# A change to a kernel

A Trainium2 kernel in Tile. Each change is traced through the code before it is run; then its result is given, and at the end why.

## The reference

~~~python
import jax, jax.numpy as jnp
from jax import lax
import numpy as np
D_MODEL = 2048
BATCH = 1
SEQ = 512
DEPTH = 2
CHUNK = 64
D_MIX = D_MODEL
D_GLA = D_MIX // 2
D_ATT = D_MIX - D_GLA
GLA_HEADS = 4
GLA_DK = D_GLA // 2 // GLA_HEADS
GLA_DV = D_GLA // GLA_HEADS
GLA_KW = GLA_HEADS * GLA_DK
GLA_GATE_RANK = 16
GLA_TAU = 16.0
ATT_HEADS = 8
ATT_HD = D_ATT // ATT_HEADS
LEFT_CHUNKS = 8
BAND = (LEFT_CHUNKS + 1) * CHUNK
REL_CLIP = 128
N_REL = 2 * REL_CLIP + 1
EPS = 1e-6
SPLIT_SIZES = (GLA_KW, GLA_KW, D_GLA, D_GLA, GLA_GATE_RANK, D_ATT, D_ATT, D_ATT, D_ATT)
D_IN = GLA_KW * 2 + D_GLA * 2 + GLA_GATE_RANK + D_ATT * 4
kernel_name = "hymba_gla_chunkattn_sandwich"
def rmsnorm(x, g):
    xf = x.astype(jnp.float32)
    y = xf * lax.rsqrt(jnp.mean(xf * xf, axis=-1, keepdims=True) + EPS) * g.astype(jnp.float32)
    return y.astype(x.dtype)
def split_columns(z):
    points = []
    acc = 0
    for s in SPLIT_SIZES[:-1]:
        acc += s
        points.append(acc)
    return jnp.split(z, points, axis=-1)
def gla_chunk_causal(q, k, v, log_a):
    out_dtype = v.dtype
    B, S, H, DK = q.shape
    DV = v.shape[-1]
    nc = S // CHUNK
    qf = q.astype(jnp.float32).reshape(B, nc, CHUNK, H, DK) * (DK ** -0.5)
    kf = k.astype(jnp.float32).reshape(B, nc, CHUNK, H, DK)
    vf = v.astype(jnp.float32).reshape(B, nc, CHUNK, H, DV)
    L = jnp.cumsum(log_a.astype(jnp.float32).reshape(B, nc, CHUNK, H, DK), axis=2)
    L_end = L[:, :, -1]
    k_dec = kf * jnp.exp(L_end[:, :, None] - L)
    U = jnp.einsum('bnchk,bnchv->bnhkv', k_dec, vf)
    A = jnp.exp(L_end)
    def step(state, inp):
        a, u = inp
        new = a[..., None] * state + u
        return new, new
    init = jnp.zeros((B, H, DK, DV), jnp.float32)
    _, states = lax.scan(step, init, (jnp.swapaxes(A, 0, 1), jnp.swapaxes(U, 0, 1)))
    states = jnp.swapaxes(states, 0, 1)
    o = jnp.einsum('bnchk,bnhkv->bnchv', qf, states)
    return o.reshape(B, S, H, DV).astype(out_dtype)
def chunk_band_attention(q, k, v, rel_bias):
    B, S, H, D = q.shape
    nc = S // CHUNK
    qc = q.reshape(B, nc, CHUNK, H, D)
    pad = ((0, 0), (LEFT_CHUNKS * CHUNK, 0), (0, 0), (0, 0))
    kp = jnp.pad(k, pad).reshape(B, nc + LEFT_CHUNKS, CHUNK, H, D)
    vp = jnp.pad(v, pad).reshape(B, nc + LEFT_CHUNKS, CHUNK, H, D)
    band_idx = jnp.arange(nc)[:, None] + jnp.arange(LEFT_CHUNKS + 1)[None, :]
    kb = kp[:, band_idx].reshape(B, nc, BAND, H, D)
    vb = vp[:, band_idx].reshape(B, nc, BAND, H, D)
    scores = jnp.einsum('bnqhd,bnkhd->bnhqk', qc, kb,
                        preferred_element_type=jnp.float32) * (D ** -0.5)
    qi = jnp.arange(CHUNK)[:, None] + LEFT_CHUNKS * CHUNK
    kj = jnp.arange(BAND)[None, :]
    rel = jnp.clip(qi - kj, -REL_CLIP, REL_CLIP) + REL_CLIP
    bias = rel_bias.astype(jnp.float32)[:, rel]
    key_chunk = band_idx - LEFT_CHUNKS
    valid = jnp.repeat(key_chunk >= 0, CHUNK, axis=1)
    scores = jnp.where(valid[None, :, None, None, :], scores + bias[None, None], -jnp.inf)
    p = jax.nn.softmax(scores, axis=-1).astype(v.dtype)
    o = jnp.einsum('bnhqk,bnkhd->bnqhd', p, vb)
    return o.reshape(B, S, H, D)
def hybrid_layer(x, w_in, w_out, g_pre, g_post, w_alpha, b_alpha, g_gla, g_att, rel_bias):
    B, S, _ = x.shape
    h = rmsnorm(x, g_pre)
    z = h @ w_in
    gq, gk, gv, gg, ga, aq, ak, av, ag = split_columns(z)
    log_a = jax.nn.log_sigmoid((ga @ w_alpha + b_alpha).astype(jnp.float32)) / GLA_TAU
    o_gla = gla_chunk_causal(gq.reshape(B, S, GLA_HEADS, GLA_DK),
                             gk.reshape(B, S, GLA_HEADS, GLA_DK),
                             gv.reshape(B, S, GLA_HEADS, GLA_DV),
                             log_a.reshape(B, S, GLA_HEADS, GLA_DK))
    o_gla = rmsnorm(o_gla, g_gla.reshape(GLA_HEADS, GLA_DV)).reshape(B, S, D_GLA)
    o_gla = o_gla * jax.nn.silu(gg)
    o_att = chunk_band_attention(aq.reshape(B, S, ATT_HEADS, ATT_HD),
                                 ak.reshape(B, S, ATT_HEADS, ATT_HD),
                                 av.reshape(B, S, ATT_HEADS, ATT_HD), rel_bias)
    o_att = rmsnorm(o_att, g_att.reshape(ATT_HEADS, ATT_HD)).reshape(B, S, D_ATT)
    o_att = o_att * jax.nn.silu(ag)
    y = jnp.concatenate([o_gla, o_att], axis=-1) @ w_out
    return x + rmsnorm(y, g_post)
def setup_inputs(seed: int = 0) -> dict:
    key = jax.random.key(seed)
    ks = jax.random.split(key, 10)
    x = jax.random.normal(ks[0], (BATCH, SEQ, D_MODEL), jnp.float32)
    w_in = jax.random.normal(ks[1], (DEPTH, D_MODEL, D_IN), jnp.float32) * (D_MODEL ** -0.5)
    w_out = jax.random.normal(ks[2], (DEPTH, D_MIX, D_MODEL), jnp.float32) * (D_MIX ** -0.5)
    g_pre = 1.0 + 0.02 * jax.random.normal(ks[3], (DEPTH, D_MODEL), jnp.float32)
    g_post = 1.0 + 0.02 * jax.random.normal(ks[4], (DEPTH, D_MODEL), jnp.float32)
    w_alpha = jax.random.normal(ks[5], (DEPTH, GLA_GATE_RANK, GLA_KW), jnp.float32) * (GLA_GATE_RANK ** -0.5)
    b_alpha = 0.1 * jax.random.normal(ks[6], (DEPTH, GLA_KW), jnp.float32)
    g_gla = 1.0 + 0.02 * jax.random.normal(ks[7], (DEPTH, D_GLA), jnp.float32)
    g_att = 1.0 + 0.02 * jax.random.normal(ks[8], (DEPTH, D_ATT), jnp.float32)
    rel_bias = 0.1 * jax.random.normal(ks[9], (DEPTH, ATT_HEADS, N_REL), jnp.float32)
    return {"x": x, "w_in": w_in, "w_out": w_out, "g_pre": g_pre, "g_post": g_post,
            "w_alpha": w_alpha, "b_alpha": b_alpha, "g_gla": g_gla, "g_att": g_att,
            "rel_bias": rel_bias}
def reference(x, w_in, w_out, g_pre, g_post, w_alpha, b_alpha, g_gla, g_att, rel_bias):
    h = x
    for l in range(DEPTH):
        h = hybrid_layer(h, w_in[l], w_out[l], g_pre[l], g_post[l], w_alpha[l], b_alpha[l],
                         g_gla[l], g_att[l], rel_bias[l])
    return h
_drawn_inputs = setup_inputs
def setup_inputs(seed=0):
    import zlib
    import numpy as np
    out = dict(_drawn_inputs(seed))
    spreads = {}
    factors = {}
    for name, (base, spread) in spreads.items():
        noise = np.random.default_rng([zlib.crc32(name.encode()), seed]).standard_normal(out[name].shape)
        drawn = base * np.exp(spread * noise) if base else spread * noise
        out[name] = __import__('jax').numpy.asarray(drawn.astype(out[name].dtype))
    for name, factor in factors.items():
        out[name] = (out[name] * factor).astype(out[name].dtype)
    return out
~~~

## The kernel

This version passes the check below. Parts that the changes do not touch are left out, as marked.

~~~python
# ... lines 1 to 4 stand in the diff
from concourse._compat import with_exitstack
F32 = mybir.dt.float32
F32R = mybir.dt.float32r
BF16 = mybir.dt.bfloat16
AF = mybir.ActivationFunctionType
ALU = mybir.AluOpType
PSUM = bass.MemoryType.PSUM
DRAM = bass.MemoryType.DRAM
P = 128
L = 2
S = 512
D = 2048
W = 512
NT = S // P
KT = D // P
NCH = KT // 2
NB_IN = 14
NB = NB_IN + D // W
# ... lines 23 to 34 stand in the diff
    g_cols: bass.AP,
    g_post: bass.AP,
    rel: bass.AP,
    consts: bass.AP,
    out: bass.AP,
):
    nc = tc.nc
    cpool = ctx.enter_context(tc.tile_pool(name="cpool", bufs=1))
    slots = ctx.enter_context(tc.tile_pool(name="slots", bufs=1))
    ring = ctx.enter_context(tc.tile_pool(name="ring", bufs=4))
    tmp = ctx.enter_context(tc.tile_pool(name="tmp", bufs=8))
    small = ctx.enter_context(tc.tile_pool(name="small", bufs=6))
# ... lines 47 to 49 left out
    def act_table(name):
        tc.keep_in_program_order(nc.scalar.preload_act_table_set(name))
    act_table("silu_and_others")
    serial = [0]
    def nm(s):
        serial[0] += 1
        return f"{s}_{serial[0]}"
    def slot(tag, shape, dtype=F32):
        return slots.tile([P] + shape, dtype, tag=tag, name=nm(tag))
    def rtile(tag, shape=(2, W), dtype=F32, bufs=4):
        return ring.tile([P] + list(shape), dtype, tag=tag, name=nm(tag), bufs=bufs)
    def t2(shape=(512,), dtype=F32):
        return tmp.tile([P] + list(shape), dtype, tag="t2", name=nm("t2"))
    def ev():
        return tmp.tile([P, 512], F32, tag="ev", name=nm("ev"), bufs=6)
    def sgt(shape):
        return tmp.tile([P] + shape, F32, tag="sg", name=nm("sg"), bufs=2)
    def sm(cols, tag="sm", bufs=None):
        return small.tile([P, cols], F32, tag=tag, name=nm(tag), **({"bufs": bufs} if bufs else {}))
    def aux():
        return ps_ax.tile([P, 512], F32, tag="ax", name=nm("ax"))
    def dram(shape, name):
        return dpool.tile(shape, F32, tag=name, name=name)
    x_mid = dram([S, D], "x_mid")
    sg_d = [[dram([S, 1024], f"sg{l}{h}") for h in range(2)] for l in range(L)]
    sa_d = [{(n, c): dram([P, 1024], f"{n}{l}{c}") for n in ("S1", "S2", "S3", "S4", "A22") for c in range(4)} for l in range(L)]
    so_d = [{(n, c): dram([P, 1024], f"o{n}{l}{c}") for n in ("S1", "S2", "S3", "S4") for c in range(4)} for l in range(L)]
    oa_d = [{(h, c): dram([P, 1024], f"oa{l}{h}{c}") for h in range(2) for c in range(4)} for l in range(L)]
# ... lines 78 to 83 stand in the diff
        nc.scalar.copy(hi, src)
        nc.vector.tensor_tensor(out=lo, in0=src, in1=hi.bitcast(F32), op=ALU.subtract)
    def split_scaled(hi, lo, src, scale):
        nc.scalar.activation(hi, src, AF.Copy, scale=scale)
        nc.vector.scalar_tensor_tensor(
            out=lo, in0=src, scalar=scale, in1=hi.bitcast(F32), op0=ALU.mult, op1=ALU.subtract
        )
    gcol = cpool.tile([P, L * 2 * KT], F32, tag="gcol", name="gcol")
# ... lines 92 to 97 left out
    CO = (0, 4, 1, 5, 2, 6, 3, 7)
    OO = (5, 4, 7, 6, 2, 3, 0, 1)
    PAIRS = ((GG0, GG1), (AV0, AV1), (QK01, QK23), (QK45, QK67), (GK, GQ), (GV0, GV1))
    W23 = (NB_IN + 2, NB_IN + 3)
    FIRST = (
        [("P1", c) for c in range(4)] + [("P5", c) for c in range(4)]
        + [("P6", 0), ("P3", 0), ("P6", 1), ("P3", 1), ("P6", 2), ("P6", 3), ("P3", 2), ("P3", 3)]
    )
# ... lines 106 to 125 stand in the diff
                p["r", c] = self.fetch(rtile("raw"), b1, top)
            elif k == "P6":
                p["r", c] = self.fetch(rtile("raw"), b1, bottom)
            elif k == "P7" and end:
                p["r", c] = self.fetch(rtile("raw"), b1, top)
                p["r2", c] = self.fetch(rtile("raw"), b1, bottom)
            elif k == "P7":
                p["r", c] = self.fetch(rtile("raw"), b0, top)
            elif k == "P2":
# ... lines 135 to 137 left out
                self.a = rtile("sa", (2, 512), F32R)
                nc.sync.dma_start(flat(self.a), src)
        def high(self):
# ... lines 141 to 153 left out
            self.wh = rtile("wh", dtype=F32R)
            last_cast[0] = nc.scalar.copy(self.wh, src).ins
        def low(self):
            self.wl = rtile("wl", dtype=F32R, bufs=3)
            nc.vector.tensor_tensor(out=self.wl, in0=self.src, in1=self.wh.bitcast(F32), op=ALU.subtract)
            if self.kind == "P2":
                h = self.pair["H", self.c]
# ... lines 161 to 168 stand in the diff
            stream += [Job(l, k, c, b0, b1, pr) for k, c in PROD]
        for b in (NB_IN, NB_IN + 1):
            stream += [Job(l, "std", c, b) for c in OO]
        pr = {}
        stream += [Job(l, k, c, *W23, pr) for k, c in PROD_END]
    done = {"load": 0, "high": 0, "low": 0}
    cursor = [0]
    def prepare(what, n):
        while done[what] < min(n, len(stream)):
            getattr(stream[done[what]], what)()
            done[what] += 1
# ... lines 180 to 191 left out
    tasks = []
# ... lines 193 to 207 left out
    def until(cond):
        while not cond():
            assert tasks or delayed
            pump(1)
# ... lines 212 to 215 left out
        def __init__(self, rate, skip=0):
# ... lines 217 to 224 left out
    def std_gemm(l, blk, outs, chunks, operand, evac, rate=0.0, skip=0, lag=0):
        pss = {o: ps_mm.tile([P, W], F32, tag="mm", name=nm("mm")) for o in outs}
        pace = Pace(rate, skip)
        outs, n = list(outs), len(chunks)
        order = [(i, o) for i in range(n - lag) for o in outs]
        order += [(i, o) for o in outs for i in range(n - lag, n)]
        jobs = {}
        for i, o in order:
            c = chunks[i]
            if i not in jobs:
                jobs[i] = take(l, blk, "std", c)
            job = jobs[i]
            a = operand(o // 2, c)
            for kk in range(2):
                t = slice(kk * 256 + (o % 2) * P, kk * 256 + (o % 2 + 1) * P)
                ops = ((0, job.wh), (0, job.wl), (1, job.wh))
                for m, (part, rhs) in enumerate(ops):
                    nc.tensor.matmul(
                        pss[o], a[:, part, t], rhs[:, kk, :],
                        start=(i == 0 and kk == 0 and m == 0),
                        stop=(i == n - 1 and kk == 1 and m == 2),
                    )
            if o == outs[-1] and (i < n - lag or i == n - 1):
                ahead()
            if i == n - 1:
                evac(o, pss[o])
# ... lines 251 to 257 stand in the diff
        target = {"P1": "X", "P5": "Y", "P6": "X", "P3": "Y", "P7": "X", "P2": "Y", "P4": "X"}
        starts = ["P1", "P5", "P2"]
        if end:
            target.update(P2="Z", P4="Y")
            starts.append("P4")
        prod = PROD_END if end else PROD
        pace = Pace(rate, skip)
        keep = {}
        def copies(name, src):
# ... lines 267 to 288 stand in the diff
            a = job.a if job.a is not None else A[{"P1": (0, 0, c), "P2": (1, 0, c), "P4": (1, 1, c)}[k]]
            out_ps = acc[target[k]]
            fresh = k in starts and c == 0
            for kk in range(2):
                if feature_major:
                    for ft in range(4):
                        f = slice(ft * P, (ft + 1) * P)
                        tok = slice(kk * 256, (kk + 1) * 256)
                        dst = out_ps[ft // 2][:, (ft % 2) * 256 : (ft % 2 + 1) * 256]
# ... lines 298 to 304 left out
                else:
                    for t in ts:
                        tok = slice(kk * 256 + t * P, kk * 256 + (t + 1) * P)
# ... lines 308 to 345 left out
    def settled(src, comb):
        if comb is None:
            return src
        z = t2()
        comb(z)
        return z
# ... lines 352 to 357 left out
    def square_sum(out_ss, pieces):
        n = len(pieces)
        ss = sm(5)
        nc.gpsimd.memset(ss[:, n : n + 1], EPS)
        for i, a in enumerate(pieces):
            j = t2((a.shape[-1],), BF16)
            nc.scalar.activation(j, a, AF.Square, scale=D ** -0.5, accum_out=ss[:, i : i + 1])
        nc.vector.tensor_reduce(out=out_ss, in_=ss[:, : n + 1], axis=mybir.AxisListType.X, op=ALU.add)
    A21 = ("g8", "g11", "g0", "g1")
    KEEP = ("g14", "g15", "g2", "g3")
# ... lines 368 to 407 stand in the diff
                for j in range(2):
                    nc.tensor.transpose(
# ... lines 410 to 436 stand in the diff
            op = slot(tags[stage[0] % 4], [2, 512], F32R)
            stage[0] += 1
            with tc.issue_after(last_cast[0]):
                split(op[:, 0, :], op[:, 1, :], src)
            nc.gpsimd.dma_start(dst[name, c], flat(op))
        for c in range(4):
# ... lines 443 to 456 left out
    def token_sums(l):
        return make_sums(sa_d[l], STAGE, lambda c: (full[0, c][:, 0, :], full[0, c][:, 1, :], full[1, c][:, 0, :], full[1, c][:, 1, :]))
    def output_sums(l):
        def parts(c):
            tiles = [t2() for _ in range(4)]
            for half in range(2):
                nc.sync.dma_start(
                    tiles[2 * half].rearrange("p (k n) -> p k n", k=2),
                    of_att[l][c][:, :, half * 256 : (half + 1) * 256],
                )
                nc.sync.dma_start(tiles[2 * half + 1], of_gla[l][half, c])
            return tiles
# ... lines 469 to 477 stand in the diff
    for i in range(10):
        nc.tensor.matmul(ps_w, warm[:, 0:P], warm, start=True, stop=True)
    nc.gpsimd.memset(mhalf, -0.5)
    nc.vector.tensor_copy(later, cst[:, P : 2 * P])
    fg_weights = {}
    def load_forget_gate(l):
        wga = [slot(tag, [n, 96], F32R) for tag, n in (("g6", 10), ("g7", 6))]
        wga_f = t2((KT, 16))
        nc.sync.dma_start(wga_f, w_ga[l].rearrange("p (k r) -> p k r", k=KT))
        raw = slot("g12", [2, 512])
# ... lines 488 to 490 left out
        wal, gaT = fac[0:98, 0, :], fac[0:98, 1, :]
        yield
        for k0, tl in ((0, wga[0]), (10, wga[1])):
            n = tl.shape[1]
            parts = tl.rearrange("p k (g c r) -> p k g c r", g=3, c=2)
            for g in range(3):
                split(parts[:, :, g, 0, :], parts[:, :, g, 1, :], wga_f[:, k0 : k0 + n, :])
            yield
        nc.scalar.copy(wal, raw[0:98, 0, :])
        nc.vector.tensor_tensor(
            out=wal[64:97, :], in0=raw[64:97, 0, :], in1=wal[64:97, :].bitcast(F32), op=ALU.subtract
# ... lines 502 to 526 stand in the diff
            for half in range(2):
                for k in range(2 * KT):
                    kt, i = k // 2, k % 2
                    op = A[kt // 8, half, (kt // 2) % 4]
                    nc.tensor.matmul(
                        ps[0:96, half * 256 : (half + 1) * 256], wga[kt // 10][:, kt % 10, :],
                        op[:, i, (kt % 2) * 256 : (kt % 2 + 1) * 256],
                        start=(k == 0), stop=(k == 2 * KT - 1),
# ... lines 535 to 541 stand in the diff
            )
            nc.gpsimd.dma_start(fac_d[l][0:98], flat(fac)[0:98])
            yield
        def forget_gate_decay():
            fac = slot("g8", [2, 512], F32R)
            nc.sync.dma_start(flat(fac)[0:98], fac_d[l][0:98])
            wal, gaT = fac[0:98, 0, :], fac[0:98, 1, :]
# ... lines 549 to 588 left out
            fgate["done"] = True
            yield
        def operand_in(half, ch):
            key = (ch // 4, half, ch % 4)
            if key not in fresh:
                until(lambda: key in A)
# ... lines 595 to 604 stand in the diff
        act_table("natural_log_exp_and_others")
        av = {}
        AVT = {1: ("g0", "g1"), 0: ("g2", "g3")}
        def av_consume(j, h, t, src, comb):
            if (j, h) not in av:
# ... lines 610 to 616 stand in the diff
        biases = {}
        HEADS = (2, 3, 0, 1, 6, 7, 4, 5)
        def load_bias(n):
            if n >= 8:
                return
# ... lines 622 to 629 stand in the diff
        class Head:
            def __init__(self, hd, qk, s):
                self.hd = hd
                self.qh, self.ql, self.kh, self.kl = (z[:, s, :] for z in qk)
                self.lsum, self.ss = sm(4), sm(4)
                self.prob, self.pt = {}, {}
                self.ps_o = None
            def scores(self, i):
                lk = (i + 1) * P
                n = max(lk, 256)
                t = slice(i * P, (i + 1) * P)
                ps = aux()
                nc.tensor.matmul(ps[:, :n], self.qh[:, t], self.kh[:, :n], start=True, stop=False)
# ... lines 643 to 652 stand in the diff
                    self.el = sm(4)
                    nc.vector.scalar_tensor_tensor(
                        out=self.el, in0=self.lsum, scalar=EPS, in1=self.lsum, op0=ALU.mult, op1=ALU.mult
                    )
                    load_bias(HEADS.index(self.hd) + 2)
            def trans(self, i):
                lk = (i + 1) * P
                ps = aux()
# ... lines 661 to 667 left out
            def mix(self, i):
                hd = self.hd
# ... lines 670 to 684 left out
            def gate(self):
                v, cf = sm(4), sm(4)
                nc.vector.tensor_tensor(out=v, in0=self.ss, in1=self.el, op=ALU.add)
                rsqrt(cf, v)
                for i in range(NT):
                    dst = self.sg[:, i, :]
                    nc.vector.scalar_tensor_tensor(
                        out=dst, in0=self.ps_o[:, i * P : (i + 1) * P], scalar=cf[:, i : i + 1], in1=dst,
                        op0=ALU.mult, op1=ALU.mult,
                    )
            def turn(self):
                c, kk = self.hd // 2, self.hd % 2
                if kk == 0:
                    turned[c] = [slot(tag, [2, 512], F32R) for tag in ("g16", "g17")]
                ps = aux()
                for t in range(NT):
                    nc.tensor.transpose(ps[:, t * P : (t + 1) * P], self.sg[:, t, :], ident)
                kt = 8 + self.hd
# ... lines 703 to 742 left out
        def qk_consume(p):
            sets = {}
            def f(j, h, b, src, comb):
                if j not in sets:
                    if (p, j) == (1, 0):
                        until(lambda: 2 in heads_done)
                    sets[j] = [slot(tag, [2, 512], F32R) for tag in QKT[p, j]]
                z = settled(src, comb).rearrange("p (f n) -> p f n", f=2)
# ... lines 751 to 766 stand in the diff
        def transpose_q(t, z):
            yield
            ps = aux()
            for f in range(4):
                nc.tensor.transpose(ps[:, f * P : (f + 1) * P], z[:, f * P : (f + 1) * P], ident)
            for i in range(2):
# ... lines 773 to 777 left out
        def kq_consume(j, h, t, src, comb):
            if j:
                if not gqT:
                    until(lambda: 6 in heads_done)
                    gqT.extend(slot(tag, [2, 512]) for tag in ("g12", "g13"))
                tasks.insert(0, transpose_q(2 * h + t, settled(src, comb)))
                return
            if not kdh:
# ... lines 786 to 794 stand in the diff
        og = {}
        class Unit:
            def __init__(self, h, p, gvh, gvl, prev):
                self.h, self.p, self.gvh, self.gvl = h, p, gvh, gvl
                self.st = slot(f"g{9 + p}", [4, 256])
                self.prev = prev.st[:, 3, :] if p else None
            def outer(self):
# ... lines 802 to 805 left out
                for tt in range(2):
                    ops = []
                    for cc in range(2):
                        r = slice(cc * 64, (cc + 1) * 64)
                        kh, kl = kdh[p][r, tt, hk], kdl[p][r, tt, hk]
# ... lines 811 to 818 left out
            def states(self):
                h, p = self.h, self.p
                tag = "sg" if (2 * h + p) % 2 else "bias"
                self.sg = tmp.tile([P, 2, 256], F32, tag=tag, name=nm(tag), bufs=2)
# ... lines 823 to 860 left out
            def gate(self):
                for tt in range(2):
                    nc.vector.scalar_tensor_tensor(
                        out=self.sg[:, tt, :], in0=self.ps_o[:, tt * 256 : (tt + 1) * 256],
                        scalar=self.r[:, tt : tt + 1], in1=self.sg[:, tt, :], op0=ALU.mult, op1=ALU.mult,
                    )
            def turn(self):
# ... lines 868 to 880 left out
                for f in range(2):
                    kt = 2 * h + f
                    nc.scalar.activation(
                        full_o[:, f * 256 : (f + 1) * 256], ps[:, f * 256 : (f + 1) * 256], AF.Copy,
                        scale=gcol[:, l * 2 * KT + KT + kt : l * 2 * KT + KT + kt + 1],
# ... lines 886 to 918 left out
        gvh, gvl = {}, {}
# ... lines 920 to 922 left out
        def fetch_operands(k, c):
            passed.add((k, c))
            for i in range(4):
                if ("P1", 3) in passed and 2 * i in heads_done and (0, i) not in op_att:
                    op_att[0, i] = slot(f"a11{i}", [2, 512], F32R)
                    nc.sync.dma_start(flat(op_att[0, i]), oa_d[l][0, i])
            if k == "P4":
                i = OO[c] - 4
                op_att[1, i] = rtile("sa", (2, 512), F32R)
                nc.sync.dma_start(flat(op_att[1, i]), oa_d[l][1, i])
        def gv_consume(j, h, t, src, comb):
            if (j, h) not in gvh:
# ... lines 935 to 941 stand in the diff
        A.clear()
        def operand_out(half, ch):
            if ch >= 4:
                return op_att[half, ch - 4]
            until(lambda: (half, ch) in og)
            return og[half, ch]
# ... lines 948 to 971 left out
        def finish_token(t, xs):
# ... lines 973 to 976 left out
            end = last and t == NT - 1
            step = 512 if end else xs[0].shape[-1]
            for i in range(D // step):
                h, o = i * step // 1024, i * step % 1024
                xt, yt = piece(xs, i * step, step), ys[t, h][:, o : o + step]
# ... lines 982 to 997 left out
        std_gemm(l, NB_IN, range(NT), OO, operand_out, out_evac(0), rate=1.7, lag=1)
# ... lines 999 to 1007 left out
        def w_consume(j, h, t, src, comb):
            o = 2 * h + t
            z = t2()
            comb(z)
            project(o, 2 + j, z, gains[j])
            if (j, h, t) == (0, 0, 1):
                for i in range(8):
                    del A[i // 4, 0, i % 4]
                tasks.append(finish(0, xs0))
# ... lines 1017 to 1023 stand in the diff
        if not last:
            tasks.append(finish(1, xs1))
    for l in range(L):
        layer(l)
    drain()
_OUTS = [((S, D), "float32")]
def kernel(**inputs):
    import numpy as np
    import concourse.bacc as _bacc
    from concourse.bass_utils import run_bass_kernel_spmd as _run
    inp = {k: np.asarray(v) for k, v in inputs.items()}
# ... lines 1035 to 1043 left out
    wb = np.stack(blocks, axis=1)
    wb = wb.reshape(L, NB, NCH, 2, P, W).transpose(0, 1, 2, 4, 3, 5).reshape(L, NB, NCH, P, 2 * W)
    w_ga = w_in[:, :, ga : ga + 16].reshape(L, KT, P, 16).transpose(0, 2, 1, 3).reshape(L, P, KT * 16)
    wal = np.concatenate([inp["w_alpha"]] * 6 + [inp["b_alpha"][:, None, :]] * 2, axis=1)
    go = np.concatenate([inp["g_gla"], inp["g_att"]], axis=1)
    gcols = np.concatenate([inp["g_pre"].reshape(L, KT, P), go.reshape(L, KT, P)], axis=1)
    gcols = gcols.transpose(2, 0, 1).reshape(P, L * 2 * KT)
    rb = inp["rel_bias"]
    ext = np.concatenate([np.repeat(rb[:, :, -1:], 384, axis=2), rb[:, :, 255:0:-1], rb[:, :, 0:1]], axis=2)
    rel = np.broadcast_to(ext[:, :, None, :], ext.shape[:2] + (P, 640))
    i = np.arange(P)
    same = (i[:, None] // 64) == (i[None, :] // 64)
# ... lines 1056 to 1063 stand in the diff
    arrays, args = {}, []
    for name, a in arrays_in.items():
        a = np.ascontiguousarray(a)
        arrays[f"in_{name}_dram"] = a
        args.append(nc.dram_tensor(f"in_{name}_dram", a.shape, mybir.dt.from_np(a.dtype), kind="ExternalInput").ap())
    for i, (shape, dtype) in enumerate(_OUTS):
        args.append(nc.dram_tensor(f"out_{i}_dram", shape, mybir.dt.from_np(np.dtype(dtype)), kind="ExternalOutput").ap())
# ... lines 1071 to 1074 left out
~~~

## The check

Each version is built for the chip and then run in the instruction-level simulator with its race detector on. The run must end, and the outputs must be finite and agree with the reference within bounds. A version can fail by a data race, a semaphore race, a deadlock, NaN or inf, wrong values, a read of memory that it has not written, or a refusal by the build. The simulator fills memory that was never written with NaN and refuses most reads of bytes that still belong to an earlier tile. Tile gives a tile its slot at its first write; tiles of one tag take their slots in the order in which the code first writes them, while other ready work may be reordered; a deadlock over slots is found when the kernel is built.

## Change 1, to the kernel above

~~~diff
--- before.py
+++ after.py
@@ -1,4 +1,4 @@
-from contextlib import ExitStack
+from contextlib import ExitStack, nullcontext
 import concourse.bass as bass
 import concourse.tile as tile
 from concourse import mybir
@@ -23,12 +23,14 @@
 EPS = 1e-6
 QS = 128 ** -0.5
 NEG = -3.0e38
+MASKED = -1.0e30
 (AG0, AG1, GG0, GG1, GK, GQ, GV0, GV1, AV0, QK01, QK23, AV1, QK45, QK67) = range(NB_IN)
 @with_exitstack
 def hybrid_trunk(
     ctx: ExitStack,
     tc: tile.TileContext,
     x: bass.AP,
+    xt: bass.AP,
     w: bass.AP,
     w_ga: bass.AP,
     w_alpha: bass.AP,
@@ -78,6 +80,7 @@
     of_att = [[dram([P, 2, 512], f"fa{l}{c}") for c in range(4)] for l in range(L)]
     of_gla = [{(h, c): dram([P, 512], f"fg{l}{h}{c}") for h in range(2) for c in range(4)} for l in range(L)]
     fac_d = [dram([P, 1024], f"fac{l}") for l in range(L)]
+    r_d = [dram([S, 1], f"r{l}") for l in range(L)]
     def flat(t):
         return t.bitcast(F32).rearrange("p a b -> p (a b)")
     def split(hi, lo, src):
@@ -106,20 +109,31 @@
     PROD = FIRST + [(p, c) for p in ("P7", "P2", "P4") for c in range(4)]
     PROD_END = FIRST + [(p, c) for p in ("P2", "P7", "P4") for c in range(4)]
     LEFT = {"P5": "S1", "P6": "S2", "P3": "S4", "P7": "S3", "P4": "A22"}
-    last_cast = [None]
+    last_cast, last_load = [None], [None]
+    rows = {}
     class Job:
         def __init__(self, l, kind, c, b0, b1=None, pair=None):
             self.l, self.kind, self.c, self.b0, self.b1, self.pair = l, kind, c, b0, b1, pair
             self.a = None
         def fetch(self, tile_, blk, c):
-            nc.sync.dma_start(tile_, w[self.l, blk, c].rearrange("p (k n) -> p k n", k=2))
+            last_load[0] = nc.sync.dma_start(tile_, w[self.l, blk, c].rearrange("p (k n) -> p k n", k=2)).ins
             return tile_
         def load(self):
             k, c, p, b0, b1 = self.kind, self.c, self.pair, self.b0, self.b1
             end = b0 == W23[0]
             top, bottom = (c + 4, c) if end else (c, c + 4)
             if k == "std":
-                self.raw = self.fetch(rtile("raw"), b0, c)
+                i = done["load"]
+                if i < NCH:
+                    load_columns(i, 0)
+                    self.raw = self.fetch(rtile("raw"), b0, c)
+                    load_columns(i, 1)
+                else:
+                    self.raw = self.fetch(rtile("raw"), b0, c)
+                if NCH - 1 <= i < NCH + 3:
+                    half, j = divmod(i - NCH + 1, 2)
+                    with tc.issue_after(last_load[0]):
+                        rows[half, j] = load_row(half, j, x, nc.sync)
             elif k == "P1":
                 p["H", c] = self.fetch(rtile("H"), b0, top)
             elif k == "P5":
@@ -161,8 +175,8 @@
                 nc.vector.tensor_tensor(out=h, in0=h, in1=self.src, op=ALU.add)
     stream = []
     for l in range(L):
-        stream += [Job(l, "std", c, AG0) for c in CO]
-        stream += [Job(l, "std", c, AG0) for c in CO]
+        for _ in range(min(l, 1) + 1):
+            stream += [Job(l, "std", c, AG0) for c in CO]
         stream += [Job(l, "std", c, AG1) for c in CO]
         for b0, b1 in PAIRS:
             pr = {}
@@ -251,7 +265,7 @@
             pace()
     A = {}
     roles = ["XY", "YX"]
-    def fast_gemm(l, pair, consume, rate=0.0, skip=0, feature_major=False, after=None, end=False, lag=0):
+    def fast_gemm(l, pair, consume, rate=0.0, skip=0, feature_major=False, after=None, end=False, lag=0, scaled=True):
         b0 = pair[0]
         acc = {n: [ps_mm.tile([P, W], F32, tag="mm", name=nm("mm")) for _ in range(2)] for n in roles[0]}
         roles.reverse()
@@ -267,22 +281,31 @@
             keep[name] = []
             for t in range(2):
                 e = ev()
-                nc.scalar.copy(e, src[t])
+                if scaled:
+                    nc.scalar.activation(e, src[t], AF.Copy, scale=inv_rms(l, 2 * (name == "p5") + t))
+                else:
+                    nc.scalar.copy(e, src[t])
                 keep[name].append(e)
-        def combine(a, b, op):
+        def combine(ps, h, t, kept, sign, op):
             def f(dst):
-                nc.vector.tensor_tensor(out=dst, in0=a, in1=b, op=op)
+                if scaled:
+                    r = (inv_rms if sign > 0 else neg_inv_rms)(l, 2 * h + t)
+                    nc.vector.scalar_tensor_tensor(out=dst, in0=ps, scalar=r, in1=kept, op0=ALU.mult, op1=op)
+                elif sign > 0:
+                    nc.vector.tensor_tensor(out=dst, in0=ps, in1=kept, op=op)
+                else:
+                    nc.vector.tensor_tensor(out=dst, in0=kept, in1=ps, op=ALU.subtract)
             return f
         def finished(k, t):
             x_, y_ = acc["X"][t], acc["Y"][t]
             if k == "P3":
-                consume(1, 0, t, None, combine(y_, keep["x"][t], ALU.subtract))
+                consume(1, 0, t, None, combine(y_, 0, t, keep["x"][t], 1, ALU.subtract))
             elif k == "P7":
-                consume(1, 1, t, None, combine(keep["p5"][t], x_, ALU.subtract))
+                consume(1, 1, t, None, combine(x_, 1, t, keep["p5"][t], -1, ALU.add))
             elif k == "P2":
-                consume(0, 0, t, None, combine(acc[target[k]][t], keep["p1"][t], ALU.add))
+                consume(0, 0, t, None, combine(acc[target[k]][t], 0, t, keep["p1"][t], 1, ALU.add))
             elif k == "P4" and end:
-                consume(0, 1, t, None, combine(y_, keep["x"][t], ALU.add))
+                consume(0, 1, t, None, combine(y_, 1, t, keep["x"][t], 1, ALU.add))
             elif k == "P4":
                 consume(0, 1, t, x_, None)
         def matmuls(job, k, c, ts):
@@ -368,40 +391,66 @@
     STAGE = ("g16", "g17", "g4", "g5")
     XS0 = (("g6", "g7"), ("g12", "g13"))
     XS1 = ("g9", "g10")
+    def load_row(half, j, src, q):
+        t = 2 * half + j
+        if half == 0:
+            row = [slot(tag, [1024]) for tag in XS0[j]]
+        elif j == 0:
+            row = [slot(tag, [1024]) for tag in XS1]
+        else:
+            row = [tmp.tile([P, 512], F32, tag=tag, name=nm(tag), bufs=2) for tag in ("bias", "bias", "sg", "sg")]
+        o = 0
+        for z in row:
+            q.dma_start(z, src[t * P : (t + 1) * P, o : o + z.shape[-1]])
+            o += z.shape[-1]
+        return row
     def load_tokens(half, src, q):
-        xs = []
-        for j in range(2):
-            t = 2 * half + j
-            if half == 0:
-                row = [slot(tag, [1024]) for tag in XS0[j]]
-            elif j == 0:
-                row = [slot(tag, [1024]) for tag in XS1]
-            else:
-                row = [tmp.tile([P, 512], F32, tag=tag, name=nm(tag), bufs=2) for tag in ("bias", "bias", "sg", "sg")]
-            o = 0
-            for z in row:
-                q.dma_start(z, src[t * P : (t + 1) * P, o : o + z.shape[-1]])
-                o += z.shape[-1]
-            xs.append(row)
-        return xs
+        return [load_row(half, j, src, q) for j in range(2)]
     def piece(row, c0, n):
         wd = row[0].shape[-1]
         return row[c0 // wd][:, c0 % wd : c0 % wd + n]
     full = {}
-    def prep_half(l, half, xs):
-        ss, r = sm(2), sm(2)
+    columns = set()
+    def full_tile(half, c):
+        return rtile("H") if half == 0 else slot(KEEP[c], [2, 512])
+    def load_columns(i, half):
+        kh, c = divmod(CO[i], 4)
+        if kh == 0:
+            full[half, c] = full_tile(half, c)
+        with tc.issue_after(last_load[0]) if last_load[0] else nullcontext():
+            last_load[0] = nc.sync.dma_start(full[half, c][:, kh, :], xt[half, CO[i]]).ins
+        columns.add(i)
+    norm = [small.tile([P, 3, NT], F32, tag="norm", name=nm("norm"), bufs=2) for _ in range(L)]
+    normed = set()
+    def inv_rms(l, t):
+        return norm[l][:, 0, t : t + 1]
+    def neg_inv_rms(l, t):
+        return norm[l][:, 1, t : t + 1]
+    def rms(l, t):
+        return norm[l][:, 2, t : t + 1]
+    def token_norms(l, half, xs):
+        cols = slice(2 * half, 2 * half + 2)
+        ss = sm(2)
         for j in range(2):
             square_sum(ss[:, j : j + 1], xs[j])
             yield
+        r = norm[l][:, 0, cols]
         rsqrt(r, ss)
+        nc.vector.tensor_scalar(out=norm[l][:, 1, cols], in0=r, scalar1=-1.0, scalar2=None, op0=ALU.mult)
+        nc.vector.tensor_tensor(out=norm[l][:, 2, cols], in0=ss, in1=r, op=ALU.mult)
         for j in range(2):
-            for z in xs[j]:
-                nc.vector.tensor_scalar(out=z, in0=z, scalar1=r[:, j : j + 1], scalar2=None, op0=ALU.mult)
-            yield
+            t = 2 * half + j
+            nc.gpsimd.dma_start(r_d[l][t * P : (t + 1) * P, :], inv_rms(l, t))
+        normed.add((l, half))
+        yield
+    def norm_row(l, tok, n):
+        z = t2((tok.stop - tok.start,))
+        nc.sync.dma_start(z[0:n], r_d[l][tok, :].rearrange("s o -> o s").partition_broadcast(n))
+        return z
+    def prep_chunk(l, half, ch, xs):
         base = l * 2 * KT
-        h_end = next((i for i, z in enumerate(stream) if z.l == l - 1 and z.b0 == W23[0] and z.kind == "P4"), 0) + 1
-        for ch in CO:
-            kh, c = divmod(ch, 4)
+        kh, c = divmod(ch, 4)
+        if l:
             ps = aux()
             for kk in range(2):
                 kt = 2 * ch + kk
@@ -410,27 +459,45 @@
                         ps[:, kk * 256 + j * P : kk * 256 + (j + 1) * P], piece(xs[j], kt * P, P), ident
                     )
             if kh == 0:
-                while half == 0 and l and done["low"] < min(h_end + c, len(stream)):
+                h_end = next(i for i, z in enumerate(stream) if z.l == l - 1 and z.b0 == W23[0] and z.kind == "P4")
+                while half == 0 and done["low"] < min(h_end + 1 + c, len(stream)):
                     yield
-                full[half, c] = rtile("H") if half == 0 else slot(KEEP[c], [2, 512])
-            dst = full[half, c][:, kh, :]
-            for kk in range(2):
-                kt = 2 * ch + kk
-                nc.scalar.activation(
-                    dst[:, kk * 256 : (kk + 1) * 256], ps[:, kk * 256 : (kk + 1) * 256], AF.Copy,
-                    scale=gcol[:, base + kt : base + kt + 1],
-                )
-            if half == 0:
-                op = slot(f"a1{kh + 1}{c}", [2, 512], F32R)
-            elif kh == 0:
-                op = slot(A21[c], [2, 512], F32R)
+                full[half, c] = full_tile(half, c)
+        dst = full[half, c][:, kh, :]
+        for kk in range(2):
+            kt = 2 * ch + kk
+            g, d = gcol[:, base + kt : base + kt + 1], dst[:, kk * 256 : (kk + 1) * 256]
+            if l:
+                nc.scalar.activation(d, ps[:, kk * 256 : (kk + 1) * 256], AF.Copy, scale=g)
+            elif kk:
+                nc.vector.tensor_scalar(out=d, in0=d, scalar1=g, scalar2=None, op0=ALU.mult)
             else:
-                op = rtile("sa", (2, 512), F32R)
-            split(op[:, 0, :], op[:, 1, :], dst)
-            if half and kh:
-                nc.gpsimd.dma_start(sa_d[l]["A22", c], flat(op))
-            A[kh, half, c] = op
-            yield
+                nc.scalar.activation(d, d, AF.Copy, scale=g)
+        if half == 0:
+            op = slot(f"a1{kh + 1}{c}", [2, 512], F32R)
+        elif kh == 0:
+            op = slot(A21[c], [2, 512], F32R)
+        else:
+            op = rtile("sa", (2, 512), F32R)
+        split(op[:, 0, :], op[:, 1, :], dst)
+        if half and kh:
+            nc.gpsimd.dma_start(sa_d[l]["A22", c], flat(op))
+        A[kh, half, c] = op
+        yield
+    def prep_half(l, half, xs):
+        for ch in CO:
+            yield from prep_chunk(l, half, ch, xs)
+        yield from token_norms(l, half, xs)
+    def prep_first():
+        for i, ch in enumerate(CO):
+            while i not in columns:
+                yield
+            for half in range(2):
+                yield from prep_chunk(0, half, ch, None)
+        for half in range(2):
+            while (half, 1) not in rows:
+                yield
+            yield from token_norms(0, half, [rows[half, j] for j in range(2)])
     def make_sums(dst, tags, parts):
         stage = [0]
         def put(name, c, src):
@@ -469,9 +536,7 @@
         return make_sums(so_d[l], ("g0", "g1", "g2", "g3"), parts)
     nc.scalar.dma_start(gcol, g_cols)
     nc.scalar.dma_start(cst, consts)
-    xs_first = load_tokens(0, x, nc.sync)
-    prepare("load", 2)
-    xs_second = load_tokens(1, x, nc.sync)
+    prepare("load", 4)
     warm = t2((S,), BF16)
     nc.vector.memset(warm, 0.0)
     ps_w = aux()
@@ -502,25 +567,29 @@
         )
         fg_weights[l] = (wga, raw, fac, wal, gaT)
         yield
-    tasks.append(prep_half(0, 0, xs_first))
-    tasks.append(prep_half(0, 1, xs_second))
+    tasks.append(prep_first())
     tasks.append(load_forget_gate(0))
     def layer(l):
         last = l == L - 1
-        act_table("silu_and_others")
-        def gate(half, q, t, src):
+        if l:
+            act_table("silu_and_others")
+        def gate(half, q, t, src, scale=1.0):
             dst = t2()
-            nc.scalar.activation(dst, src, AF.Silu)
+            nc.scalar.activation(dst, src, AF.Silu, scale=scale)
             nc.gpsimd.dma_start(sg_d[l][half][t * P : (t + 1) * P, q * W : (q + 1) * W], dst)
         def gate_evac(half, q):
             def f(o, ps):
-                gate(half, q, o, ps)
+                until(lambda: (l, o // 2) in normed)
+                gate(half, q, o, ps, inv_rms(l, o))
             return f
         def gate_consume(j, h, t, src, comb):
-            gate(0, j, 2 * h + t, settled(src, comb))
+            t += 2 * h
+            gate(0, j, t, settled(src, comb), 1.0 if comb is not None else inv_rms(l, t))
         decay = []
         fgate = {}
         a_end = sm(32, "a_end", 2)
+        def until_normed(half):
+            assert (l, half) in normed
         def forget_gate():
             wga, raw, fac, wal, gaT = fg_weights[l]
             ps = aux()
@@ -535,7 +604,9 @@
                     )
                     if k % 8 == 7:
                         yield
-            nc.vector.tensor_copy(raw[0:96, 1, :], ps[0:96, :])
+            until_normed(1)
+            row = norm_row(l, slice(0, S), 96)
+            nc.vector.tensor_tensor(out=raw[0:96, 1, :], in0=ps[0:96, :], in1=row[0:96, :], op=ALU.mult)
             nc.scalar.copy(gaT, raw[0:98, 1, :])
             nc.vector.tensor_tensor(
                 out=gaT[32:64, :], in0=raw[32:64, 1, :], in1=gaT[32:64, :].bitcast(F32), op=ALU.subtract
@@ -595,10 +666,15 @@
                 fresh.add(key)
             return A[key]
         fresh = set()
-        std_gemm(l, AG0, (0, 1), CO, operand_in, gate_evac(1, 0), rate=1.2)
-        tasks.append(token_sums(l))
-        tasks.append(forget_gate())
-        std_gemm(l, AG0, (2, 3), CO, operand_in, gate_evac(1, 0), rate=0.8)
+        if l:
+            std_gemm(l, AG0, (0, 1), CO, operand_in, gate_evac(1, 0), rate=1.2)
+            tasks.append(token_sums(l))
+            tasks.append(forget_gate())
+            std_gemm(l, AG0, (2, 3), CO, operand_in, gate_evac(1, 0), rate=0.8)
+        else:
+            tasks.append(token_sums(l))
+            tasks.append(forget_gate())
+            std_gemm(l, AG0, range(NT), CO, operand_in, gate_evac(1, 0), rate=1.0, lag=2)
         std_gemm(l, AG1, range(NT), CO, operand_in, gate_evac(1, 1), rate=1.3, lag=2)
         drain()
         fast_gemm(l, PAIRS[0], gate_consume)
@@ -610,7 +686,7 @@
                 av[j, h] = slot(AVT[j][h], [2, 512])
             dst = av[j, h][:, t, :]
             if comb is None:
-                nc.scalar.copy(dst, src)
+                nc.scalar.activation(dst, src, AF.Copy, scale=inv_rms(l, 2 * h + t))
             else:
                 comb(dst)
         fast_gemm(l, PAIRS[1], av_consume)
@@ -622,8 +698,7 @@
             b = tmp.tile([P, 512], F32, tag="bias", name=nm("bias"), bufs=2)
             src = rel[l, HEADS[n]]
             nc.sync.dma_start(b, bass.AP(tensor=src.tensor, offset=src.offset + 127, ap=[[639, P], [1, 512]]))
-            nc.scalar.activation(b, b, AF.Copy, scale=-1.0)
-            nc.vector.memset(b[0:64, 448:512], -NEG)
+            nc.vector.memset(b[0:64, 448:512], MASKED)
             biases[HEADS[n]] = b
         heads_done = set()
         turned = {}
@@ -643,10 +718,11 @@
                 nc.tensor.matmul(ps[:, :n], self.qh[:, t], self.kl[:, :n], start=False, stop=False)
                 nc.tensor.matmul(ps[:, :n], self.ql[:, t], self.kh[:, :n], start=False, stop=True)
                 pr = self.prob[i] = t2((lk,))
+                nc.scalar.activation(pr, biases[self.hd][:, 512 - lk : 512], AF.Copy, scale=rms(l, i))
                 nmx = sm(1)
                 nc.vector.tensor_tensor_reduce(
-                    out=pr, in0=ps[:, :lk], in1=biases[self.hd][:, 512 - lk : 512], op0=ALU.add, op1=ALU.min,
-                    scale=1.0, scalar=-NEG, accum_out=nmx,
+                    out=pr, in0=ps[:, :lk], in1=pr, op0=ALU.add, op1=ALU.min,
+                    scale=neg_inv_rms(l, i), scalar=-NEG, accum_out=nmx,
                 )
                 nc.scalar.activation(pr, pr, AF.Exp, bias=nmx, scale=-1.0, accum_out=self.lsum[:, i : i + 1])
                 if i == 0:
@@ -751,16 +827,19 @@
                 hs = slice(h * 256, (h + 1) * 256)
                 hi, lo = sets[j][2 * b][:, :, hs], sets[j][2 * b + 1][:, :, hs]
                 if b == 0:
-                    split_scaled(hi, lo, z, -QS)
+                    split_scaled(hi, lo, z, QS)
                 else:
+                    nc.vector.tensor_tensor(
+                        out=z, in0=z, in1=norm_row(l, hs, P).unsqueeze(1).to_broadcast([P, 2, 256]), op=ALU.mult
+                    )
                     split(hi, lo, z)
                 if h and b:
                     tasks.append(attend(4 * p + 2 * j, sets[j]))
             return f
         load_bias(0)
         load_bias(1)
-        fast_gemm(l, PAIRS[2], qk_consume(0), rate=2.1, feature_major=True)
-        fast_gemm(l, PAIRS[3], qk_consume(1), rate=2.1, feature_major=True)
+        fast_gemm(l, PAIRS[2], qk_consume(0), rate=2.1, feature_major=True, scaled=False)
+        fast_gemm(l, PAIRS[3], qk_consume(1), rate=2.1, feature_major=True, scaled=False)
         until(lambda: 0 in heads_done)
         tasks.insert(0, forget_gate_decay())
         kdh, kdl, gqT = [], [], []
@@ -786,9 +865,14 @@
                 until(lambda: "done" in fgate)
                 kdh.extend(slot(tag, [2, 512], F32R) for tag in ("g8", "g11"))
                 kdl.extend(slot(tag, [2, 512], F32R) for tag in ("g14", "g15"))
-            kd = settled(src, comb)
-            z = kd if comb is not None else t2()
-            nc.vector.tensor_tensor(out=z, in0=kd, in1=decay[h][:, t, :], op=ALU.mult)
+            z = settled(src, comb)
+            if comb is None:
+                kd, z = z, t2()
+                nc.vector.scalar_tensor_tensor(
+                    out=z, in0=kd, scalar=inv_rms(l, 2 * h + t), in1=decay[h][:, t, :], op0=ALU.mult, op1=ALU.mult
+                )
+            else:
+                nc.vector.tensor_tensor(out=z, in0=z, in1=decay[h][:, t, :], op=ALU.mult)
             split(kdh[h][:, t, :], kdl[h][:, t, :], z)
         fast_gemm(l, PAIRS[4], kq_consume, rate=2.1)
         gla_done = set()
@@ -935,7 +1019,10 @@
                 until(lambda: 4 in heads_done)
                 gvh[j, h] = slot(GV[j][h], [2, 512], F32R)
                 gvl[j, h] = slot(GV[j][2 + h], [2, 512], F32R)
-            split(gvh[j, h][:, t, :], gvl[j, h][:, t, :], settled(src, comb))
+            if comb is None:
+                split_scaled(gvh[j, h][:, t, :], gvl[j, h][:, t, :], src, inv_rms(l, 2 * h + t))
+            else:
+                split(gvh[j, h][:, t, :], gvl[j, h][:, t, :], settled(src, comb))
             if h and t:
                 tasks.append(gla_heads(j, [gvh[j, p] for p in range(2)], [gvl[j, p] for p in range(2)]))
         fast_gemm(l, PAIRS[5], gv_consume, rate=2, after=fetch_operands)
@@ -1017,7 +1104,7 @@
             if last and (j, h) == (0, 1):
                 for _ in finish_token(o, xs1[t]):
                     pass
-        fast_gemm(l, W23, w_consume, rate=3, end=True, lag=3 if last else 0)
+        fast_gemm(l, W23, w_consume, rate=3, end=True, lag=3 if last else 0, scaled=False)
         for c in range(4):
             del A[1, 1, c]
         drain()
@@ -1056,8 +1143,9 @@
     later = np.where(same & (i[:, None] > i[None, :]), 1.0 / 16.0, 0.0)
     ind = np.where((i[:, None] // 64) == np.arange(2)[None, :], 1.0 / 16.0, 0.0)
     consts = np.concatenate([np.eye(P), later, ind, np.ones((P, P))], axis=1).astype(np.float32)
+    xt = inp["x"].reshape(2, 256, NCH, 2, P).transpose(0, 2, 4, 3, 1).reshape(2, NCH, P, 512)
     arrays_in = {
-        "x": inp["x"].reshape(S, D), "w": wb, "w_ga": w_ga, "w_alpha": wal, "g_cols": gcols,
+        "x": inp["x"].reshape(S, D), "xt": xt, "w": wb, "w_ga": w_ga, "w_alpha": wal, "g_cols": gcols,
         "g_post": inp["g_post"], "rel": rel, "consts": consts,
     }
     nc = _bacc.Bacc("TRN2", target_bir_lowering=False, num_devices=1, dynamic_dma_scratch_size=2048)
~~~

### Trace

1. The diff in order:
   - Adds `nullcontext`, `MASKED`, input `xt`, DRAM tiles `r_d` and `last_load`.
   - `Job.load` now loads columns and rows beside `raw`. Layer 0 has one AG0 pass.
   - `fast_gemm` gains `scaled`, with new copies and combines.
   - `load_row`, `load_columns`, `norm`, `token_norms`, `norm_row`, `prep_chunk` and `prep_first` replace the old preparation (tags H, g6-g15, bias, sg, sa, sm, t2 and others).
   - Gates, forget gate, AV, scores, k, gk and gv apply 1/rms later, and the bias is multiplied by rms.
   - The host builds `xt`.

2. Does `xt` have the layout of the old transposes? `reshape(2,256,NCH,2,P).transpose(0,2,4,3,1)` gives [half, ch, p, kk, token], flattened to 512 columns. Column kk*256+token, partition p holds feature ch*256+kk*128+p, which is `kt = 2*ch+kk`. The old PSUM position was `kk * 256 + j * P`, so the layouts agree. Signature order and dictionary order both put `xt` second.

3. Are columns written before they are read? `prepare` increments `done["load"]` after each load, so i is the job index.
   - i=0: CO[0]=0, kh=0, allocates `full[0,0]` in H and `full[1,0]` in g14, writes column half 0.
   - i=1: chunk 4, kh=1, same tiles, columns 512-1023.
   - i=7: chunk 7, completes c=3.

   `prep_first` waits for `i not in columns`. `std_gemm` calls `take` before `operand`, so the load of the wanted chunk precedes its `until`. Both halves of `full` are written before `token_sums` reads them. Each chunk is scaled in place, kk=0 on ScalarE and kk=1 on VectorE, and `split` follows on the same tile, so Tile orders it.

4. Do the rows arrive for the norms? i=7,8,9,10 give (0,0),(0,1),(1,0),(1,1). Jobs 0-15 are std, so each passes through this branch. `gate_evac` waits for `normed`. With lag=2, out 0 finishes after jobs 6 and 7 are taken, and the generator then needs load 8. Out 2 needs load 10. How far loads run ahead is in omitted lines 180-191. With four `raw` slots, load 10 needs only low 6, which needs `wl` of job 3 released by matmuls already issued. Nothing in the slots prevents it; only the unseen prefetch depth remains.

5. Can the chained sync loads form a cycle? Raw 10 waits for low 6, low 6 for matmul 3, and matmul 3 for columns 0-3, all earlier in the chain. `issue_after` adds no edge back. Rows use g6, g7, g12, g13, g9, g10, bias and sg. `load_forget_gate` reuses g6, g7, g12 and g13, and it is appended behind `prep_first`; the pump's choice is in omitted lines, and `tasks.insert(0, ...)` elsewhere suggests the first task goes first. In that order the rows are first. No cycle appears from printed lines.

6. Is `norm` right? `square_sum` yields mean square plus EPS. Plane 0 is its -0.5 power, plane 1 its negation, and plane 2 `ss * r`, the square root. Columns 0-1 are written for half 0 and 2-3 for half 1. Two tiles in a two-slot tag serve the two layers. `mhalf` is set before any task runs.

7. Do the block-product combinations survive scaling?
   - P3 gives r*Y - r*x for half 0.
   - P7 gives (-r)*X + r*p5 with half 1's r, because `2 * (name == "p5")` selects tokens 2 and 3.
   - P2 gives r*acc + r*p1 for half 0.
   - P4 without end passes raw PSUM, and the consumers of the scaled products each apply r: gate, AV, gk, and gv by `split_scaled`. GQ is j=1 and always has a comb.
   - The output projection uses `scaled=False`, with the old signs.

   Each `scalar_tensor_tensor` takes one PSUM tensor and one SBUF tensor. The Trainium skill's PSUM page allows at most one PSUM tensor input on VectorE, and this holds.

8. Are q and k right? Feature-major PSUM has tokens on the free axis, so k is multiplied by a broadcast row of r for `hs`. For j=0, h=1, z is the PSUM tile itself, written in place in fp32, which is a legal VectorE 4-byte write. The other input is the SBUF row. q keeps QS only. Scores become (ps + bias*rms)*(-r) = -(r*ps + bias), and min gives the negative maximum. `Exp` with scale -1 and bias nmx is the old formula. The masked block is -1e30*rms, finite, then about +1e30 after the sign, and exp gives 0. `pr` is first written by the activation over exactly lk columns, then updated elementwise.

9. Is `scale=neg_inv_rms(l, i)` legal in `tensor_tensor_reduce`? It is a [P,1] fp32 pointer scalar next to an immediate. The VectorE page describes per-partition scalar operands, but the Trainium skill does not say whether this instruction's builder takes one. This stays a build risk.

10. Who writes what `norm_row` reads? `token_norms` stores [128,1] pieces of `r_d` on the gpsimd queue, and sync reads them later. The DMA page gives no order between DMAs without a semaphore; both touch a Tile DRAM tile, whose dependency supplies the wait. `until_normed(1)` asserts both halves for the forget gate. Attention comes after `drain()`. The read view is [1, n] broadcast to n partitions against a two-dimensional destination; whether the builder accepts the singleton is not printed. Only row[0:96] is read for the gate, and exactly 0:96 was written.

11. Does the extra t2 tile exhaust eight slots? The row is released at the one multiply that follows it. `settled` adds at most one more. Some omitted head code keeps `prob` and `pt` tiles, so the full count cannot be formed, but growth is one short-lived tile.

12. Does a longer AG0 pass starve PSUM? It takes four mm tiles, as AG1 already does. Their evacuation waits on norms, which depend on rows and small tiles, not on mm. The forget gate uses aux. Layer 1 keeps the old split, and `token_norms` reads its xs before the bias and sg tags are taken again.

13. Weighing: no value, sign, index or slot fault is established. The riskiest new access is the `r_d` round trip, closed by Tile's dependency on the DRAM tile and by the `normed` conditions. Residual risks are builder acceptance of the broadcast view and the pointer scale, and the unseen prefetch depth. The forecast is a pass.

Verdict before the run: it passes the check (chance of passing: 73 in 100).

### Result

The version passed the check. It also gave the right result on a Trainium2 chip.

## Why change 1 passed

A near version produced NaN or inf:

~~~text
NonfiniteError: dt.float32@bias_1952_10168_set:[[512, 128], [1, 512]]_scaled_and_biased has 4096 nonfinite elements, 6.25%
~~~

From that version to this one:

~~~diff
--- before.py
+++ after.py
@@ -24,4 +24,5 @@
 QS = 128 ** -0.5
 NEG = -3.0e38
+MASKED = -1.0e30
 (AG0, AG1, GG0, GG1, GK, GQ, GV0, GV1, AV0, QK01, QK23, AV1, QK45, QK67) = range(NB_IN)
 @with_exitstack
@@ -698,5 +699,5 @@
             src = rel[l, HEADS[n]]
             nc.sync.dma_start(b, bass.AP(tensor=src.tensor, offset=src.offset + 127, ap=[[639, P], [1, 512]]))
-            nc.vector.memset(b[0:64, 448:512], NEG)
+            nc.vector.memset(b[0:64, 448:512], MASKED)
             biases[HEADS[n]] = b
         heads_done = set()
~~~

The weak point is the mask, because the bias is now multiplied by `rms(l, i)` before it meets the scores: `nc.scalar.activation(pr, biases[self.hd][:, 512 - lk : 512], AF.Copy, scale=rms(l, i))`. With `NEG = -3.0e38`, any rms above about 1.134 passes the fp32 limit of about 3.403e38 and gives -inf.

The near version's message names a `bias` tile, step 512 over 128 partitions by 512 columns, in its scaled form. Its 4096 nonfinite elements are 6.25% of 65536, exactly the 64 × 64 block `b[0:64, 448:512]`. Width 512 means lk = 512, so i = 3. The layer is likely 1: its input is `x + rmsnorm(y, g_post)`, whose rms should lie near 1.4, while layer 0's drawn x has rms near 1.

The two differing places define `MASKED = -1.0e30` and store it with `memset`. The scaled product then stays near -1e30. `scale=neg_inv_rms(l, i)` turns it into about +1e30, below `scalar=-NEG`, so the min still finds the true row minimum. `Exp` with `scale=-1.0` sends the masked entries to 0. The deciding rule is the fp32 range together with the check's ban on inf on the way. What the near version would give on a chip was not run.

The trace in hindsight. Step 8 decided it: "-1e30*rms, finite", followed through the sign change, the min and the exponential. It did not compute the overflow that the older constant would cause, and step 13 ranked the `r_d` round trip as riskiest.

Step 10 is false where it says "`until_normed(1)` asserts both halves": the code asserts only `(l, half) in normed` for half 1. In layer 0 the loop in `prep_first` finishes half 0 before half 1. Step 10 also misstates the read view as "[1, n] broadcast to n partitions": in `norm_row` the view is as long as `tok`, 512 tokens for 96 partitions in the forget gate and 256 tokens for 128 partitions in `qk_consume`.

The pass settles the doubts about the pointer scale (step 9), the broadcast view (step 10) and the prefetch depth (step 4). Steps 4, 5 and 11 leaned on left-out prefetch, pump and head code, and step 12's order for layer 1 is not fully printed either.

To carry over. When a masked bias gains a data-dependent scale before it is added to scores, multiply the mask constant by the largest plausible scale and compare with the fp32 limit, then check that it still vanishes in the exponential.
